# A change to a kernel

A Trainium2 kernel in raw Bass. Each change is traced through the code before it is run; then its result is given, and at the end why.

## The inputs

From the reference program:

~~~python
D_MODEL = 1024
BATCH = 1
SEQ = 256
DEPTH = 2
CHUNK = 64
EPS = 1e-6
N_A = DEPTH // 2
N_B = DEPTH - N_A
A_CHUNK = 128
A_DFF = 2 * D_MODEL
A_GROUPS = 8
A_GROUP_DIM = A_DFF // A_GROUPS
B_HEADS = 16
B_HEAD_DIM = D_MODEL // B_HEADS
N_LEFT_CHUNKS = 8
BAND = (N_LEFT_CHUNKS + 1) * CHUNK
MAX_REL = 256
ATTN_SCALE = B_HEAD_DIM ** -0.5
NEG_INF = -1e30
FFN_HIDDEN = -(-8 * D_MODEL // (3 * 256)) * 256
CONV_CH = D_MODEL // 4
CONV_WIDTH = 31
MOBA_HEADS = 4
MOBA_HEAD_DIM = D_MODEL // 16
MOBA_WIDTH = MOBA_HEADS * MOBA_HEAD_DIM
MOBA_BLOCK = 256
MOBA_TOPK = 3
MOBA_Q_CHUNK = 64
GLA_HEADS = 4
GLA_WIDTH = D_MODEL // 2
GLA_DV = GLA_WIDTH // GLA_HEADS
GLA_DK = GLA_DV // 2
GLA_GATE_RANK = 16
GLA_TAU = 16.0
GLA_CHUNK = 32
MIX_WIDTH = CONV_CH + MOBA_WIDTH + GLA_WIDTH
D_FF = 2816
FFN_CONV_WIDTH = 3
NORM_EPS = 1e-6
NEG_INF_2 = -1e30
COL_A = 2 * CONV_CH
COL_B = 3 * MOBA_WIDTH
COL_C_Q = GLA_HEADS * GLA_DK
COL_C_K = GLA_HEADS * GLA_DK
COL_C_V = GLA_WIDTH
def setup_inputs(seed=0):
    out = dict(first_inputs(seed))
    for name, value in second_inputs(seed + 1).items():
        if name != "x":
            out[name + "_2"] = value
    return out
def setup_inputs(seed=0):
    import zlib
    import numpy as np
    out = dict(_drawn_inputs(seed))
    spreads = {}
    factors = {'a_sgu_norm': 4.077,
     'kv_norm': 6.094,
     'b_norm': 8.0,
     'b_rel_bias': 3.802,
     'conv_b_2': 2.864,
     'conv_ln_b_2': 6.536,
     'ffn_conv_b_2': 3.083}
    for name, (base, spread) in spreads.items():
        noise = np.random.default_rng([zlib.crc32(name.encode()), seed]).standard_normal(out[name].shape)
        drawn = base * np.exp(spread * noise) if base else spread * noise
        out[name] = __import__('jax').numpy.asarray(drawn.astype(out[name].dtype))
    for name, factor in factors.items():
        out[name] = (out[name] * factor).astype(out[name].dtype)
    return out
~~~

## The kernel

This version passes the check below. Parts that the changes do not touch are left out, as marked.

~~~python
from contextlib import ExitStack
import numpy as np
import concourse.bass as bass
from concourse import mybir
P = 128
F32 = mybir.dt.float32
F32R = mybir.dt.float32r
U32 = mybir.dt.uint32
ALU = mybir.AluOpType
ACT = mybir.ActivationFunctionType
AX = mybir.AxisListType
D = 1024
SEQ = 256
M = SEQ // P
KT = D // P
DFF_A = 2 * D
# ... lines 17 to 20 left out
HEADS, DH = 16, 64
# ... lines 22 to 37 left out
U_KVQ = U_DOWN0 + CTF
U_WO = U_KVQ + 12
U_GLU1 = U_WO + 4
# ... lines 41 to 51 left out
def two_blocks_kernel(nc, x_in, stream, cols, bs_col, ws_t, gs_row, fin_row, fin2_row, rel_rows, ffn_cw,
                      conv_w, conv_ln, moba_g, gla_g, gate_w, gate_b, gate_in, out):
    ctx = ExitStack()
    with ctx:
        def sem(name):
            return ctx.enter_context(nc.semaphore(name))
        base = 16512
        def at(name, shape, offset, dt=F32):
            return nc.alloc_sbuf_tensor_at(name, [P] + shape, dt, offset=base + 4 * offset)
        o_raw, o_hi, o_lo = 0, SLOTS * UNIT, 2 * SLOTS * UNIT
        o_x = 3 * SLOTS * UNIT
        o_xh = o_x + M * D
        o_xl = o_xh + KT * SEQ
        o_yh = o_xl + KT * SEQ
        o_yl = o_yh + 22 * SEQ
        o_sc = o_yl + 22 * SEQ
        o_c = o_sc + 9216
        o_sa, o_sb = o_yh + KT * SEQ, o_yl + KT * SEQ
# ... lines 70 to 72 left out
        x = at("x", [M, D], o_x)
        xth = at("xth", [KT, SEQ], o_xh, F32R)
        xtl = at("xtl", [KT, SEQ], o_xl, F32R)
        yth = at("yth", [22 * SEQ], o_yh, F32R)
        ytl = at("ytl", [22 * SEQ], o_yl, F32R)
        yth3 = yth[:, :].rearrange("p (k t) -> p k t", t=SEQ)
        ytl3 = ytl[:, :].rearrange("p (k t) -> p k t", t=SEQ)
# ... lines 80 to 103 left out
        frow = at("frow", [D], o_sc + 4096)
# ... lines 105 to 111 left out
        yy = at("yy", [2, M, 256], o_sc + 1024)
        us = at("us", [2, M, 512], o_sc)
        cv = at("cv", [2, 4, SEQ], o_sc + 2048)
        pr = at("pr", [2, 2, SEQ], o_sc + 4096)
# ... lines 116 to 122 stand in the diff
        hpad = at("hpad", [2, TAPS - 1 + SEQ], o_sc)
        cacc = at("cacc", [2, SEQ], o_sc + 576)
        sgc = at("sgc", [M, 256], o_sc + 1088)
        hc = at("hc", [M, 256], o_sc + 1600)
# ... lines 127 to 159 left out
        acc = [ctx.enter_context(nc.psum_tensor(f"acc{i}", [P, 512], F32)) for i in range(4)]
        tb = [ctx.enter_context(nc.psum_tensor(f"tb{i}", [P, 512], F32)) for i in range(4)]
# ... lines 162 to 166 left out
        n_add, n_tr, n_gm, n_hi, n_lo, n_sq, n_ms, n_r = (
            sem("norm_" + n) for n in ("added", "transposed", "gained", "hi", "lo", "squared", "meaned", "rms"))
        q_gm, q_hi, q_lo = sem("qnorm_gained"), sem("qnorm_hi"), sem("qnorm_lo")
# ... lines 170 to 174 left out
        k_ev, k_tr, k_cp = (sem("kvq_" + n) for n in ("kept", "transposed", "copied"))
        rb_ld, rb_ok = sem("relbias_loaded"), sem("relbias_masked")
        t_s, t_sb, t_mx, t_p, t_rd, t_pt, t_ptc, t_o, t_on = (
            sem("attn_" + n) for n in ("scores", "biased", "max", "exp", "denominator", "p_transposed", "p_kept",
                                       "pv", "normed"))
        w_tr, w_hi, w_lo = (sem("attn_out_" + n) for n in ("transposed", "hi", "lo"))
# ... lines 181 to 194 left out
        x_at0, x_A, x_Am, x_dS, x_St, x_o, x_oc = (
            sem("gla_" + n) for n in ("masked_zeroed", "scores", "scores_masked", "state_inc", "state", "o", "o_kept"))
        x_osq, x_oss, x_oms, x_or, x_on, x_ytr, x_yg, x_yh, x_yl = (
            sem("head_" + n) for n in ("squared", "summed", "meaned", "rms", "normed", "y_transposed", "y_gained",
                                       "y_hi", "y_lo"))
# ... lines 200 to 214 left out
        def pair_bank(pair, m):
            return acc[(pair % 2) * 2 + m]
# ... lines 217 to 219 left out
        PAIR_KVQ = PAIR_DOWN0
        PAIR_WO = PAIR_KVQ
        PAIR_GLU1 = PAIR_WO
        PAIR_DOWN1 = (PAIR_GLU1 + CTF) % 2
        def pair_mix(l):
# ... lines 225 to 230 stand in the diff
            if m == 0:
                eng.wait_ge(m0_done, ct + 1 + 2 * t)
            else:
                eng.wait_ge(unit_used, u + 4 * t)
# ... lines 235 to 239 left out
        OUT_END = {1: U_GLU0, 2: U_KVQ, 3: U_GLU1, 4: U_MIX, 5: gu(0) + 15, 6: gu(1), 7: gu(1) + 15, 8: TOTAL}
        OUT_PAIR = {1: PAIR_OUTA, 2: PAIR_DOWN0, 3: PAIR_WO, 4: PAIR_DOWN1, 5: pair_mix(0), 6: pair_fdown(0),
# ... lines 242 to 260 left out
        def _(pool):
# ... lines 262 to 277 left out
            def root(r):
                pool.wait_ge(n_sq, 2 * r + 2)
                pool.tensor_scalar(ssq(r, 0, 2), ssq(r, 0, 2), 1.0 / D, EPS, ALU.mult, ALU.add).then_inc(n_ms, 1)
# ... lines 281 to 294 left out
            for c in range(HEADS // 2):
                if c == 0:
                    pool.wait_ge(q_lo, 4)
# ... lines 298 to 305 left out
            pool.dma_start(frow[:, :], fin_row.to_broadcast([P, D])).then_inc(f_row, 16)
# ... lines 307 to 315 left out
            for l in range(2):
# ... lines 317 to 321 left out
                pool.wait_ge(n_lo, 4 * (4 + 2 * l) + 4)
# ... lines 323 to 325 left out
                for i in range(POOL_TAPS):
                    dst = ptap if i else cacc2
                    if i > 1:
                        pool.wait_ge(x_pa, (POOL_TAPS - 1) * l + i - 1)
                    pool.tensor_scalar(dst[:, :], hpad[:, 1, i:i + SEQ], cw[:, l, 1, i:i + 1], None,
# ... lines 331 to 341 left out
                if l == 1:
                    pool.wait_ge(f_lo, 2 * CTF)
                    pool.dma_start(frow[:, :], fin2_row.to_broadcast([P, D])).then_inc(f_row, 16)
                root(7 + 2 * l)
        @block.scalar
        def _(act):
# ... lines 348 to 356 left out
            def hi(U, t=0):
                if U >= TOTAL:
                    return
                s = U % SLOTS
                act.wait_ge(raw_ready[s], 16 * (U // SLOTS + 1) + 16 * t)
                if U >= SLOTS:
                    act.wait_ge(unit_used, U - SLOTS + 1 + 4 * t)
                act.activation(whi[:, s, :], raw[:, s, :], ACT.Copy).then_inc(hi_ready, 1)
            def norm_hi(k, q):
                m, c = divmod(q, 2)
                act.wait_ge(n_gm, 4 * k + q + 1)
                act.activation(xth[:, 4 * c:4 * c + 4, m * P:(m + 1) * P],
                               (xg0 if k == 0 else xg)[:, q, :].rearrange("p (k t) -> p k t", t=P),
                               ACT.Copy).then_inc(n_hi, 1)
# ... lines 371 to 376 left out
            def norm(k):
# ... lines 378 to 408 left out
            def spatial_keep(m):
                for b in range(4):
                    act.wait_ge(a_sp, 4 * m + b + 1)
                    act.activation(v_a[:, m, 512 * b:512 * b + 512], tb[b][:, :], ACT.Copy).then_inc(a_spc, 1)
            def gmlp_hi(jj):
                for m in range(M):
                    act.wait_ge(a_tr, 2 * jj + m + 1)
                    act.activation(yth3[:, 4 * jj:4 * jj + 4, m * P:(m + 1) * P],
                                   tb[2 * (jj % 2) + m][:, :].rearrange("p (k t) -> p k t", t=P),
                                   ACT.Copy).then_inc(a_hi, 1)
# ... lines 419 to 439 left out
            norm(1)
            def glu(e, U0, C0, k, pair):
# ... lines 442 to 448 left out
                def keep(j, t=0):
                    act.wait_ge(g_tr, CTF * e + j + 1 + 2 * t)
                    act.activation(yth[:, bass.ds((2 * j + 4 * t) * SEQ, 512)], tb[j % 2][:, :], ACT.Copy).then_inc(g_hi, 1)
# ... lines 452 to 470 left out
            norm(2)
            for q in range(4):
                m, c = divmod(q, 2)
                act.wait_ge(q_gm, q + 1)
                act.activation(yth3[:, 4 * c:4 * c + 4, m * P:(m + 1) * P],
                               xg[:, q, :].rearrange("p (k t) -> p k t", t=P), ACT.Copy).then_inc(q_hi, 1)
            def kvq_keep(j):
                for m in range(M):
                    wait_group(act, C_KVQ + j, U_KVQ + 2 * j + 2, m)
# ... lines 480 to 500 stand in the diff
                    act.wait_ge(t_pt, h + 1)
                    if i >= 2:
                        act.wait_ge(t_o, h - 1)
                    act.activation(pt[:, i % 2, :], banks[i % 2][:, 0:384], ACT.Copy).then_inc(t_ptc, 1)
                def exp(i):
                    h = h0 + i
                    for m in range(M):
                        act.wait_ge(t_mx, 2 * h + m + 1)
                        w = sb[:, i % 2, 0:P] if m == 0 else sb[:, i % 2, P:3 * P]
                        act.activation(w, w, ACT.Exp, bias=stat[:, s0 + 2 * i + m:s0 + 2 * i + m + 1],
# ... lines 511 to 529 stand in the diff
                square(FIN1, m, n_add, 4 * 3 + 2 * m + 2)
            norm(4)
            for m in range(M):
                square(5, m, f_app, m + 1)
            for l in range(2):
                U0, C0, k = gu(l), gc(l), 4 + 2 * l
                r, pair = STATS[k], pair_mix(l)
                if l == 1:
                    norm(6)
                hi(U0 + 2)
                act.wait_ge(x_ld, 48 * (l + 1))
                act.activation(ginh[:, :], gin[:, :], ACT.Copy).then_inc(x_gh, 1)
# ... lines 542 to 548 left out
                for m in range(M):
                    act.activation(g16[:, m, :], tb[0][:, RANK * m:RANK * m + RANK], ACT.Copy,
# ... lines 551 to 553 left out
                act.activation(gT[0:RANK, :], tb[2][0:RANK, 0:SEQ], ACT.Copy).then_inc(x_gTc, 1)
                act.wait_ge(x_ctr, l + 1)
                act.wait_ge(x_pad, l + 1)
                act.activation(hpad[:, :, TAPS - 1:TAPS - 1 + SEQ], tb[1][:, :].rearrange("p (a t) -> p a t", t=SEQ),
                               ACT.Copy).then_inc(x_cpad, 1)
# ... lines 559 to 566 left out
                def keep(j, dst, n=512, func=ACT.Copy, tiles=range(M)):
                    for m in tiles:
                        wait_group(act, C0 + j, U0 + MIX_END[j], m)
                        act.activation(dst[:, m, :], pair_bank(j + pair, m)[:, 0:n], func,
                                       scale=rms(r, m)).then_inc(x_ev, 1)
                act.wait_ge(n_lo, 4 * k + 4)
# ... lines 573 to 577 left out
                act.activation(flat[0], tb[3][:, :], ACT.Copy).then_inc(x_G, 1)
# ... lines 579 to 586 left out
                act.activation(kdt[:, :, :].rearrange("p m c -> p (m c)"), tb[0][:, :], ACT.Copy).then_inc(x_kdc, 1)
# ... lines 588 to 591 left out
                act.activation(mqT[:, :, :].rearrange("p a t -> p (a t)"), tb[1][:, :], ACT.Copy).then_inc(x_mcp, 1)
                act.wait_ge(x_mtr, 2 * l + 2)
                act.activation(mkT[:, :, :].rearrange("p a t -> p (a t)"), tb[2][:, :], ACT.Copy).then_inc(x_mcp, 1)
                keep(4, mv, 256)
                hi(U0 + 11)
                h_exp, h_keep = heads(HEADS + 4 * l, 4, sb2, pt2, 232 + 24 * l, [tb[1], tb[1]])
                h_exp(0)
                def o_keep(b):
                    act.wait_ge(x_o, 2 * l + b + 1)
                    act.activation(og[:, :, :].rearrange("p m (a b d) -> p b (m a) d", b=2, d=DV)[:, b, :, :],
                                   tb[0][:, :].rearrange("p (c d) -> p c d", d=DV), ACT.Copy).then_inc(x_oc, 1)
                o_keep(0)
                h_keep(0)
# ... lines 605 to 611 left out
                act.activation(yth[:, 0:512], ycs[:, :, :].rearrange("p a t -> p (a t)"), ACT.Copy).then_inc(x_yh, 1)
                keep(5, rs, 512, ACT.Silu, (0,))
                h_exp(1)
                keep(5, rs, 512, ACT.Silu, (1,))
                h_keep(1)
                h_exp(2)
                for m in range(M):
                    act.wait_ge(x_yg, 3 * l + 1 + m)
                    act.activation(yth3[:, 4:8, m * P:(m + 1) * P], xg[:, 1 + m, :].rearrange("p (k t) -> p k t", t=P),
                                   ACT.Copy).then_inc(x_yh, 1)
                h_keep(2)
                h_exp(3)
                hi(U0 + 13)
                h_keep(3)
# ... lines 626 to 628 left out
                act.activation(yth[:, 512:1024], xg[:, 0, :], ACT.Copy).then_inc(x_yh, 1)
# ... lines 630 to 652 left out
                def fhi(j, t=0):
                    act.wait_ge(f_pr, CTF * l + j + 1 + 2 * t)
                    act.activation(yth[:, bass.ds((2 * j + 4 * t) * SEQ, 512)],
                                   pr[:, j % 2, :, :].rearrange("p a t -> p (a t)"), ACT.Copy).then_inc(f_hi, 1)
# ... lines 657 to 685 left out
        def _(dve):
            def lo(U, t=0):
                if U >= TOTAL:
                    return
                s = U % SLOTS
                dve.wait_ge(hi_ready, U + 1 + 4 * t)
                dve.tensor_tensor(wlo[:, s, :], raw[:, s, :], whi[:, s, :], ALU.subtract).then_inc(lo_ready, 1)
# ... lines 693 to 705 left out
            def norm_lo(k, q):
# ... lines 707 to 709 left out
                dve.tensor_tensor(xtl[:, s[0], s[1]],
                                  (xg0 if k == 0 else xg)[:, q, :].rearrange("p (k t) -> p k t", t=P),
                                  xth[:, s[0], s[1]], ALU.subtract).then_inc(n_lo, 1)
            def norm(k):
# ... lines 714 to 730 left out
            norm(0)
# ... lines 732 to 742 left out
            def gate_lo(jj):
                for m in range(M):
                    s = slice(4 * jj, 4 * jj + 4), slice(m * P, (m + 1) * P)
                    dve.wait_ge(a_hi, 2 * jj + m + 1)
                    dve.tensor_tensor(ytl3[:, s[0], s[1]], tb[2 * (jj % 2) + m][:, :].rearrange("p (k t) -> p k t", t=P),
                                      yth3[:, s[0], s[1]], ALU.subtract).then_inc(a_lo, 1)
# ... lines 749 to 776 left out
            norm(1)
# ... lines 778 to 806 left out
            norm(2)
            for q in range(4):
                if q == 0:
                    dve.wait_ge(n_lo, 12)
                gain(q, 7, xg).then_inc(q_gm, 1)
            for q in range(4):
                m, c = divmod(q, 2)
                s = slice(4 * c, 4 * c + 4), slice(m * P, (m + 1) * P)
                dve.wait_ge(q_hi, q + 1)
                dve.tensor_tensor(ytl3[:, s[0], s[1]], xg[:, q, :].rearrange("p (k t) -> p k t", t=P),
# ... lines 817 to 836 stand in the diff
                    h = h0 + i
                    dve.wait_ge(t_p, 2 * h + 2)
                    rd = stat[:, s0 + 4 * n + 2 * i:s0 + 4 * n + 2 * i + 2]
                    dve.reciprocal(rd, stat[:, s0 + 2 * n + 2 * i:s0 + 2 * n + 2 * i + 2]).then_inc(t_rd, 1)
                    dve.wait_ge(t_rd, h + 1)
                    dve.wait_ge(t_o, h + 1)
                    dve.tensor_tensor(dst(i), o_banks[i % 2].rearrange("p (m d) -> p m d", d=DH),
                                      rd.unsqueeze(2).to_broadcast([P, M, DH]), ALU.mult).then_inc(t_on, 1)
                def begin(i):
                    h = h0 + i
                    dve.wait_ge(t_s, h + 1)
                    if i >= 2:
                        dve.wait_ge(t_pt, h - 1)
                    b = bias(i)
                    dve.scalar_tensor_tensor(sb[:, i % 2, 0:P], s_banks[i % 2][:, 0:P], scale, b[:, P:2 * P],
                                             ALU.mult, ALU.add)
                    dve.scalar_tensor_tensor(sb[:, i % 2, P:3 * P], s_banks[i % 2][:, P:3 * P], scale, b,
                                             ALU.mult, ALU.add).then_inc(t_sb, 1)
                    dve.wait_ge(t_sb, h + 1)
                    for m, w in enumerate((sb[:, i % 2, 0:P], sb[:, i % 2, P:3 * P])):
                        dve.tensor_reduce(stat[:, s0 + 2 * i + m:s0 + 2 * i + m + 1], w, AX.X, ALU.max,
                                          negate=True).then_inc(t_mx, 1)
                return begin, finish
            def rel(i):
# ... lines 861 to 882 stand in the diff
                dve.wait_ge(n_r, r + 1)
                dve.wait_ge(f_row, 16 * (e + 1))
                for m in range(M):
                    dve.scalar_tensor_tensor(x[:, m, :], x[:, m, :], rms(r, m), frow[:, :], ALU.mult,
# ... lines 887 to 890 left out
            norm(4)
            for l in range(2):
                U0, k = gu(l), 4 + 2 * l
                r, pair = STATS[k], pair_mix(l)
                if l == 1:
                    norm(6)
# ... lines 897 to 987 left out
                begin, finish = heads(HEADS + 4 * l, 4, sb2, 232 + 24 * l, lambda i: cmask[:, :],
# ... lines 989 to 1026 left out
                for m in range(M):
                    s = slice(4, 8), slice(m * P, (m + 1) * P)
                    dve.wait_ge(x_yh, 4 * l + 2 + m)
                    dve.tensor_tensor(ytl3[:, s[0], s[1]], xg[:, 1 + m, :].rearrange("p (k t) -> p k t", t=P),
                                      yth3[:, s[0], s[1]], ALU.subtract).then_inc(x_yl, 1)
# ... lines 1032 to 1036 left out
                dve.wait_ge(t_on, HEADS + 4 * l + 4)
# ... lines 1038 to 1057 left out
                def taps10(j, t=0):
                    dve.wait_ge(f_t0, CTF * l + j + 1 + 2 * t)
                    for tap, s in ((1, f_t1), (0, f_t2)):
                        back = 2 - tap
                        for a in range(4):
                            src = tb[2 * (j % 2) + a // 2][:, (a % 2) * SEQ:(a % 2 + 1) * SEQ - back]
                            dst = cv[:, j % 2, a, back:SEQ]
# ... lines 1065 to 1106 left out
        def _(pe):
# ... lines 1108 to 1111 left out
            def in_group(o, m, U, t=0, a=xth, b=xtl, norm=None, count=0, mid=None, hooks={}):
                for half in range(2):
# ... lines 1114 to 1116 left out
                    if norm is not None:
                        pe.wait_ge(norm, count + 2 * m + half + 1)
                    for kk in range(4):
                        kt = 4 * half + kk
# ... lines 1121 to 1130 left out
            def turn(o, i, n=P):
                return pe.transpose(o, i, ident[0:n, 0:n])
            def norm_turn(k, q, after=None, count=0):
                m, c = divmod(q, 2)
                if after is not None:
                    pe.wait_ge(after, count)
# ... lines 1137 to 1139 left out
            def out_product(k, U, n, pair, y0, ready, between=None, order=None, hooks={}):
                for j in range(n):
                    s = (U + j) % SLOTS
                    pe.wait_ge(lo_ready, U + j + 1)
                    ready(j)
                    for q in range(4):
                        m, c = divmod(q, 2)
                        if j == 0:
                            ready(("bank", m))
                        for kk in range(2):
                            kt = y0 + 2 * (order[j] if order else j) + kk
                            ts = slice(m * P, (m + 1) * P)
                            ws = slice(1024 * kk + 512 * c, 1024 * kk + 512 * c + 512)
                            mm = split3(out_bank(pair, m, c)[:, :], yth3[:, kt, ts], ytl3[:, kt, ts], whi[:, s, ws],
                                        wlo[:, s, ws], j == 0 and kk == 0, j == n - 1 and kk == 1)
                        if q == 3:
                            mm.then_inc(unit_used, 1)
                        elif j == n - 1:
                            mm.then_inc(out_group, 1)
                        if (j, q) in hooks:
                            hooks[j, q]()
                        if j == n - 1 and k not in (4, 8):
                            if q == 2:
                                norm_turn(k, 0, n_add, 4 * (k - 1) + 1)
                            if q == 3:
                                norm_turn(k, 1, n_add, 4 * (k - 1) + 2)
                                norm_turn(k, 2, n_add, 4 * (k - 1) + 3)
                    if between is not None:
                        between(j)
            def last_turn(k):
                return lambda: norm_turn(k, 3, n_add, 4 * (k - 1) + 4)
# ... lines 1171 to 1185 left out
            def gmlp_turn(jj):
                for m in range(M):
# ... lines 1188 to 1192 left out
                    for i in range(4):
                        mm = turn(tb[2 * (jj % 2) + m][:, i * P:(i + 1) * P], ug[:, jj % 2, m, i * P:(i + 1) * P])
                    mm.then_inc(a_tr, 1)
            for j in range(8):
                for m in range(M):
                    if j >= 2:
                        pe.wait_ge(a_ev, 2 * (j - 2) + m + 1)
                    in_group(pair_bank(j + PAIR_IN, m)[:, :], m, U_IN + 2 * j, norm=n_lo if j == 0 else None)
# ... lines 1201 to 1208 left out
            def out_a_ready(j):
                if isinstance(j, tuple):
                    pe.wait_ge(a_ev, 14 + 2 * j[1] if j[1] == 0 else 16)
                elif j % 2 == 0:
                    pe.wait_ge(a_lo, 2 * (j // 2) + 2)
            out_product(1, U_OUTA, 8, PAIR_OUTA, 0, out_a_ready, lambda j: gmlp_turn(3) if j == 0 else None)
            def glu(e, U0, k, pair):
                def glu_turn(j, t=0):
# ... lines 1217 to 1219 left out
                    for m in range(M):
                        for i in range(2):
                            mm = turn(tb[j % 2][:, i * SEQ + m * P:i * SEQ + (m + 1) * P],
                                      yy[:, j % 2, m, i * P:(i + 1) * P])
                    mm.then_inc(g_tr, 1)
                def step(j, t=0):
                    for m in range(M):
                        if j >= 2:
                            pe.wait_ge(g_mul, 2 * CTF * e + 2 * (j - 2) + m + 1 + 4 * t)
                        in_group(pair_bank(j + pair, m)[:, :], m, U0 + 2 * j, t, norm=n_lo if j == 0 else None,
                                 count=4 * k, mid=last_turn(k) if j == 0 and m == 0 else None)
# ... lines 1231 to 1238 left out
            def glu_ready(e):
                def ready(j):
                    if isinstance(j, tuple):
                        pe.wait_ge(g_mul, 2 * CTF * e + 2 * CTF - 2 * (1 - j[1]))
                    else:
                        pe.wait_ge(g_lo, CTF * e + j + 1)
# ... lines 1245 to 1272 stand in the diff
                    if i >= 2:
                        pe.wait_ge(t_on if shared else t_sb, h - 1)
                    p, c = slice(DH * (i % 2), DH * (i % 2) + DH), i // 2
                    pe.matmul(s_banks[i % 2][:, 0:P], q[p, c, 0:P], kk[p, c, 0:P], start=True, stop=True)
                    pe.matmul(s_banks[i % 2][:, P:3 * P], q[p, c, P:2 * P], kk[p, c, :], start=True,
                              stop=True).then_inc(t_s, 1)
                def p_turn(i):
                    h = h0 + i
                    pe.wait_ge(t_p, 2 * h + 2)
                    if i >= 2 or (i and p_banks[0] is p_banks[1]):
                        pe.wait_ge(t_ptc, h if p_banks[0] is p_banks[1] else h - 1)
                    for n3 in range(3):
                        mm = turn(p_banks[i % 2][:, n3 * P:(n3 + 1) * P], sb[:, i % 2, n3 * P:(n3 + 1) * P])
                    mm.then_inc(t_pt, 1)
                def pv(i):
                    h = h0 + i
                    pe.wait_ge(t_ptc, h + 1)
                    if i >= 2:
                        pe.wait_ge(t_on, h - 1)
                    o = o_banks[i % 2]
                    pe.matmul(o[:, 0:DH], pt[:, i % 2, 0:P], v(0, i), start=True, stop=True)
                    pe.matmul(o[:, DH:2 * DH], pt[:, i % 2, P:2 * P], v(0, i), start=True, stop=False)
# ... lines 1295 to 1325 stand in the diff
                norm_turn(4, q, f_app, q // 2 + 1)
            for l in range(2):
                U0, k = gu(l), 4 + 2 * l
                pair = pair_mix(l)
                def step(j, m0={}, m1={}, end=None):
                    for m in range(M):
# ... lines 1332 to 1336 left out
                        in_group(pair_bank(j + pair, m)[:, :], m, U0 + MIX_END[j] - 2, norm=n_lo if j == 0 else None,
                                 count=4 * k, mid=last_turn(k) if j == 0 and m == 0 and l else None,
                                 hooks=m1 if m else m0)
# ... lines 1340 to 1343 left out
                for m in range(M):
                    for kt in range(KT):
                        ts, ws = slice(m * P, (m + 1) * P), slice(RANK * kt, RANK * kt + RANK)
                        mm = split3(tb[0][:, RANK * m:RANK * m + RANK], xth[:, kt, ts], xtl[:, kt, ts], ginh[:, ws],
                                    ginl[:, ws], kt == 0, kt == KT - 1)
                mm.then_inc(x_g16, 1)
                def conv_turn():
                    for m in range(M):
                        pe.wait_ge(x_gated, 2 * l + m + 1)
                        for a in range(2):
                            mm = turn(tb[1][:, a * SEQ + m * P:a * SEQ + (m + 1) * P], hc[:, m, a * P:(a + 1) * P])
                    mm.then_inc(x_ctr, 1)
                def gate_turn():
                    pe.wait_ge(x_g16c, 2 * l + 2)
                    for m in range(M):
                        mm = turn(tb[2][0:RANK, m * P:(m + 1) * P], g16[:, m, :])
                    mm.then_inc(x_gT, 1)
                def qk_turn():
                    pe.wait_ge(x_ev, 10 * l + 2)
                    pe.wait_ge(x_cpad, l + 1)
                    for z in range(2):
                        for a in range(2):
                            for m in range(M):
                                mm = turn(tb[1 + z][:, a * SEQ + m * P:a * SEQ + (m + 1) * P],
# ... lines 1368 to 1383 left out
                def kd_turn():
                    pe.wait_ge(x_kd, l + 1)
                    for m in range(M):
                        for a in range(2):
                            mm = turn(tb[0][:, m * 256 + a * P:m * 256 + (a + 1) * P], dG[:, a, m * P:(m + 1) * P])
# ... lines 1389 to 1411 left out
                def mqk_turn():
                    pe.wait_ge(x_ev, 10 * l + 6)
                    pe.wait_ge(x_Am, 2 * l + 2)
                    for z in range(2):
                        for a in range(2):
                            for m in range(M):
                                mm = turn(tb[1 + z][:, a * SEQ + m * P:a * SEQ + (m + 1) * P],
# ... lines 1419 to 1453 left out
                def y_turn(m):
                    pe.wait_ge(x_on2, 2 * l + m + 1)
                    if m:
                        pe.wait_ge(x_yg, 3 * l + 1)
                    for i in range(4):
                        mm = turn(tb[0][:, i * P:(i + 1) * P], og[:, m, i * P:(i + 1) * P])
                    mm.then_inc(x_ytr, 1)
# ... lines 1461 to 1467 left out
                h_s, h_t, h_v = heads(HEADS + 4 * l, 4, mqT, mkT, sb2, pt2, lambda m, i: mv[:, m, DH * i:DH * i + DH],
                                      tb[2:4], [tb[1], tb[1]], [tb[2][:, 384:512], tb[3][:, 384:512]], shared=True)
                def all_of(*parts):
                    def run():
                        for f, a in parts:
                            f(*a)
                    return run
                step(1, m0={3: gate_turn}, end=conv_turn, m1={3: logits})
                step(2, end=cumsum, m1={3: qk_turn})
                step(3, m0={5: kd_turn}, end=all_of((gla_scores, (0,)), (gla_scores, (1,))),
                     m1={5: lambda: state_inc(0)})
# ... lines 1479 to 1481 left out
                for m in range(M):
                    pe.wait_ge(x_ev, 10 * l + 2 + m + 1)
                    for kt in range(KT):
                        ts, ws = slice(m * P, (m + 1) * P), slice(256 * kt, 256 * kt + 256)
                        mm = split3(pair_bank(4 + pair, m)[:, 0:256], xth[:, kt, ts], xtl[:, kt, ts], whi[:, s, ws],
                                    wlo[:, s, ws], kt == 0, kt == KT - 1)
                        if m == 0 and kt == 3:
# ... lines 1489 to 1494 left out
                def first_scores():
                    pe.wait_ge(x_mcp, 2 * l + 2)
                    h_s(0)
                def second_scores():
                    pe.wait_ge(x_sl, 2 * l + 2)
                    h_s(1)
                def first_pv():
                    pe.wait_ge(x_ev, 10 * l + 8)
                    h_v(0)
                step(5, m0={1: lambda: state_inc(5), 3: all_of((state_inc, (6,)), (first_scores, ())),
                            5: all_of((ln_turn, ()), (gla_out, (0,)))},
                     end=lambda: h_t(0),
                     m1={1: all_of((gla_out, (1,)), (ln_back, ())), 5: all_of((first_pv, ()), (second_scores, ()))})
                h_s(2)
# ... lines 1509 to 1513 left out
                out_product(k + 1, U0 + 11, 4, pair, 0, mix_ready, order=MIX_ORDER, hooks={
                    (0, 0): lambda: h_t(1), (0, 1): all_of((h_v, (1,)), (y_turn, (0,))), (0, 2): lambda: y_turn(1),
                    (0, 3): all_of((h_s, (3,)), (h_t, (2,))), (1, 0): lambda: h_v(2),
                    (1, 1): lambda: pe.wait_ge(x_yl, 4 * l + 3), (1, 2): lambda: h_t(3), (1, 3): lambda: h_v(3),
                    (2, 2): mo_turn})
                U1 = U0 + 15
                def ffn_turn(j, t=0):
# ... lines 1521 to 1523 left out
                    for a in range(4):
                        for m in range(M):
                            mm = turn(tb[2 * (j % 2) + a // 2][:, (a % 2) * SEQ + m * P:(a % 2) * SEQ + (m + 1) * P],
                                      us[:, j % 2, m, a * P:(a + 1) * P])
                    mm.then_inc(f_tr, 1)
                def fstep(j, t=0):
                    for m in range(M):
                        if j >= 2:
                            pe.wait_ge(f_ev, 2 * CTF * l + 2 * (j - 2) + m + 1 + 4 * t)
                        in_group(pair_bank(j + pair, m)[:, :], m, U1 + 2 * j, t, norm=n_lo if j == 0 else None,
                                 count=4 * (k + 1), mid=last_turn(k + 1) if j == 0 and m == 0 else None)
# ... lines 1535 to 1546 left out
                out_product(k + 2, U1 + 2 * CTF, CTF, pair_fdown(l), 0, ffn_ready,
                            lambda j: ffn_turn(CTF - 1) if j == 0 else None)
def _in_units(w, parts):
    units = []
    for cols in parts:
        block = np.concatenate([w[:, a:a + n] for a, n in cols], axis=1).reshape(KT, P, -1)
        if block.shape[2] == 512:
            for half in range(2):
                units.append(block[4 * half:4 * half + 4].transpose(1, 0, 2).reshape(P, UNIT))
        else:
            units.append(block.transpose(1, 0, 2).reshape(P, UNIT))
    return units
def _out_units(w):
    return list(w.reshape(-1, 2, P, D).transpose(0, 2, 1, 3).reshape(-1, P, UNIT))
# ... lines 1561 to 1565 left out
def kernel(x, a_norm, a_w_in, a_sgu_norm, a_w_spatial, a_b_spatial, a_w_out, kv_norm, w_kv, b_norm, b_w_q,
           b_rel_bias, b_w_o, ffn_norm, ffn_w_gate_up, ffn_w_down, final_norm, norm_mix_g_2, w_in_2, conv_w_2,
           conv_b_2, conv_ln_g_2, conv_ln_b_2, moba_out_g_2, gla_gate_w_2, gla_gate_b_2, gla_out_g_2, w_out_2,
           norm_ffn_g_2, ffn_w_up_2, ffn_conv_w_2, ffn_conv_b_2, ffn_w_down_2, final_g_2):
    import concourse.bacc as bacc
    from concourse.bass_utils import run_bass_kernel_spmd
    A = np.asarray
# ... lines 1573 to 1580 stand in the diff
    for l in range(2):
        w_out = _out_units(A(w_out_2)[l])
        units += _in_units(A(w_in_2)[l], mix) + [w_out[i] for i in MIX_ORDER]
        units += _in_units(A(ffn_w_up_2)[l], _gate_up(CTF)) + _out_units(A(ffn_w_down_2)[l])
    assert len(units) == TOTAL
    gains = [A(a_norm)[0], A(ffn_norm)[0], A(kv_norm), A(ffn_norm)[1], A(norm_mix_g_2)[0], A(norm_ffn_g_2)[0],
             A(norm_mix_g_2)[1], A(b_norm)[0], A(norm_ffn_g_2)[1]]
    fw, fb = A(ffn_conv_w_2), A(ffn_conv_b_2)
    taps = np.concatenate([fw, fb[:, None, :]], axis=1)
    taps = taps.reshape(2, 4, 2, CTF, 2, P).transpose(5, 0, 3, 2, 4, 1).reshape(P, 2, CTF * 16)
    cw = np.concatenate([A(conv_w_2), A(conv_b_2)[:, None, :]], axis=1)
    arrays = {
        "x_in": A(x)[0],
        "stream": np.stack(units),
        "cols": _tiles(np.stack(gains)),
        "bs_col": A(a_b_spatial)[0].T,
        "ws_t": A(a_w_spatial)[0].transpose(2, 0, 1),
        "gs_row": A(a_sgu_norm),
        "fin_row": A(final_norm)[None],
        "fin2_row": A(final_g_2)[None],
        "rel_rows": A(b_rel_bias)[0][:, MAX_REL + P + np.arange(P)[:, None] - np.arange(SEQ)[None, :]].transpose(1, 0, 2),
        "ffn_cw": taps,
        "conv_w": cw.reshape(2, 32, 2, P).transpose(3, 0, 2, 1),
        "conv_ln": np.stack([A(conv_ln_g_2), A(conv_ln_b_2)]).reshape(2, 2, 2, P).transpose(3, 1, 2, 0),
        "moba_g": _tiles(A(moba_out_g_2)),
        "gla_g": _tiles(A(gla_out_g_2)),
        "gate_w": A(gla_gate_w_2),
        "gate_b": A(gla_gate_b_2)[:, None, :],
        "gate_in": A(w_in_2)[:, :, 2304:2320].reshape(2, KT, P, RANK).transpose(0, 2, 1, 3).reshape(2, P, KT * RANK),
# ... lines 1610 to 1616 left out
    out = nc.dram_tensor("out_0", (SEQ, D), F32, kind="ExternalOutput").ap()
    two_blocks_kernel(nc, out=out, **args)
    r = run_bass_kernel_spmd(nc, [sent], core_ids=[0])
    return np.asarray(r.results[0]["out_0"]).reshape(1, SEQ, D)
~~~

## The check

Each version is built for the chip and then run in the instruction-level simulator with its race detector on. The run must end, and the outputs must be finite and agree with the reference within bounds. A version can fail by a data race, a semaphore race, a deadlock, NaN or inf, wrong values, a read of memory that it has not written, or a refusal by the build. The simulator fills memory that was never written with NaN and refuses most reads of bytes that still belong to an earlier tile.

## Change 1, to the kernel above

~~~diff
--- before.py
+++ after.py
@@ -116,7 +116,7 @@
         kT = at("kT", [KT, SEQ], o_sc)
         qT = at("qT", [KT, SEQ], o_sc + 2048)
         vt = at("vt", [M, D], o_sc + 4096)
-        st = at("st", [M, 512], o_sc + 6144)
+        st = at("st", [M, 512], o_yh + 16 * SEQ)
         sb1 = at("sb1", [2, 384], o_sc + 6144)
         pt1 = at("pt1", [2, 384], o_sc + 6912)
         rb = at("rb", [2, 2, SEQ], o_sc + 7680)
@@ -225,6 +225,7 @@
             return (PAIR_DOWN1 + l) % 2
         def pair_fdown(l):
             return (pair_mix(l) + CTF) % 2
+        KQ_BANK = [(tb[0], tb[1]), (tb[2], tb[3]), (tb[3], tb[3]), (tb[0], tb[1])]
         def out_bank(pair, m, c):
             return acc[((m + pair) % 2) * 2 + c]
         def wait_group(eng, ct, u, m, t=0):
@@ -480,21 +481,14 @@
                     if j == 0 and m == 0:
                         act.wait_ge(n_r, STATS[2] + 1)
                         act.wait_ge(q_lo, 4)
-                    if j in (2, 3):
-                        o = vt[:, m, 512 * (j - 2):512 * (j - 2) + 512]
+                    if j % 3 == 1:
+                        o = vt[:, m, 512 * (j // 3):512 * (j // 3) + 512]
                     else:
-                        i = j if j < 2 else j - 2
+                        i = (0, 0, 1, 2, 0, 3)[j]
                         if i:
                             act.wait_ge(k_tr, 2 * (i - 1) + m + 1)
                         o = st[:, m, :]
                     act.activation(o, pair_bank(j + PAIR_KVQ, m)[:, :], ACT.Copy, scale=rms(STATS[2], m)).then_inc(k_ev, 1)
-            hi(U_KVQ + 2)
-            hi(U_KVQ + 3)
-            for j in range(1, 6):
-                kvq_keep(j - 1)
-                hi(U_KVQ + 2 * j + 2)
-                hi(U_KVQ + 2 * j + 3)
-            kvq_keep(5)
             def heads(h0, n, sb, pt, s0, banks):
                 def keep(i):
                     h = h0 + i
@@ -511,19 +505,53 @@
                                        accum_out=stat[:, s0 + 2 * n + 2 * i + m:s0 + 2 * n + 2 * i + m + 1]
                                        ).then_inc(t_p, 1)
                 return exp, keep
-            h_exp, h_keep = heads(0, HEADS, sb1, pt1, 136, acc[2:4])
-            for i in range(HEADS):
-                h_exp(i)
-                if i:
-                    h_keep(i - 1)
-            h_keep(HEADS - 1)
-            for b in range(4):
+            def y_hi(b):
                 act.wait_ge(w_tr, b + 1)
                 m, c = b % 2, b // 2
                 act.activation(yth3[:, 8 + 4 * c:12 + 4 * c, m * P:(m + 1) * P],
-                               tb[b][:, :].rearrange("p (k t) -> p k t", t=P), ACT.Copy).then_inc(w_hi, 1)
-            for j in range(4):
-                hi(U_WO + j + 2)
+                               tb[2 + m][:, :].rearrange("p (k t) -> p k t", t=P), ACT.Copy).then_inc(w_hi, 1)
+            h_exp, h_keep = heads(0, HEADS, sb1, pt1, 136, [tb[2], tb[2]])
+            hi(U_KVQ + 2)
+            hi(U_KVQ + 3)
+            for j in range(1, 4):
+                kvq_keep(j - 1)
+                hi(U_KVQ + 2 * j + 2)
+                hi(U_KVQ + 2 * j + 3)
+            h_exp(0)
+            h_keep(0)
+            h_exp(1)
+            kvq_keep(3)
+            hi(U_KVQ + 10)
+            h_keep(1)
+            h_exp(2)
+            h_keep(2)
+            h_exp(3)
+            hi(U_KVQ + 11)
+            h_keep(3)
+            h_exp(4)
+            h_keep(4)
+            h_exp(5)
+            kvq_keep(4)
+            hi(U_KVQ + 12)
+            h_keep(5)
+            h_exp(6)
+            hi(U_KVQ + 13)
+            h_keep(6)
+            h_exp(7)
+            h_keep(7)
+            kvq_keep(5)
+            y_hi(0)
+            y_hi(1)
+            for i in range(8, HEADS):
+                h_exp(i)
+                if i > 8:
+                    h_keep(i - 1)
+                if i in (9, 11, 13):
+                    hi(U_WO + 2 + (i - 9) // 2)
+            h_keep(HEADS - 1)
+            y_hi(2)
+            y_hi(3)
+            hi(U_WO + 5)
             norm(3)
             glu(1, U_GLU1, C_GLU1, 3, PAIR_GLU1)
             for m in range(M):
@@ -817,20 +845,11 @@
                                   yth3[:, s[0], s[1]], ALU.subtract).then_inc(q_lo, 1)
             lo(U_KVQ + 2)
             lo(U_KVQ + 3)
-            def kq_copy(i):
-                dst, c = (kT, i) if i < 2 else (qT, i - 2)
-                for m in range(M):
-                    dve.wait_ge(k_tr, 2 * i + m + 1)
-                    dve.tensor_copy(dst[:, 4 * c:4 * c + 4, m * P:(m + 1) * P],
-                                    tb[2 * (i % 2) + m][:, :].rearrange("p (k t) -> p k t", t=P)).then_inc(k_cp, 1)
-            for j in range(1, 6):
-                lo(U_KVQ + 2 * j + 2)
-                lo(U_KVQ + 2 * j + 3)
-                if j in (1, 2):
-                    kq_copy(j - 1)
-                if j == 5:
-                    kq_copy(2)
-            kq_copy(3)
+            def kq_copy(i, m):
+                dst, c = (qT, kT)[i % 2 == 0], i // 2
+                dve.wait_ge(k_tr, 2 * i + m + 1)
+                dve.tensor_copy(dst[:, 4 * c:4 * c + 4, m * P:(m + 1) * P],
+                                KQ_BANK[i][m][:, :].rearrange("p (k t) -> p k t", t=P)).then_inc(k_cp, 1)
             def heads(h0, n, sb, s0, bias, dst, s_banks, o_banks):
                 scale = float(DH) ** -0.5
                 def finish(i):
@@ -861,22 +880,61 @@
                 dve.wait_ge(rb_ok, i // 2 + 1)
                 return rb[:, (i // 2) % 2, i % 2, :]
             qTo = qT[:, :, :].rearrange("p c (m d) -> p c m d", d=P)
-            begin, finish = heads(0, HEADS, sb1, 136, rel,
-                                  lambda i: qTo[:, i // 2, :, DH * (i % 2):DH * (i % 2) + DH],
-                                  acc[0:2], [tb[0][:, 0:P], tb[1][:, 0:P]])
-            for i in range(HEADS):
-                begin(i)
-                if i:
-                    finish(i - 1)
-            finish(HEADS - 1)
-            for b in range(4):
+            def y_lo(b):
                 m, c = b % 2, b // 2
                 s = slice(8 + 4 * c, 12 + 4 * c), slice(m * P, (m + 1) * P)
                 dve.wait_ge(w_hi, b + 1)
-                dve.tensor_tensor(ytl3[:, s[0], s[1]], tb[b][:, :].rearrange("p (k t) -> p k t", t=P),
+                dve.tensor_tensor(ytl3[:, s[0], s[1]], tb[2 + m][:, :].rearrange("p (k t) -> p k t", t=P),
                                   yth3[:, s[0], s[1]], ALU.subtract).then_inc(w_lo, 1)
-            for j in range(4):
-                lo(U_WO + j + 2)
+            begin, finish = heads(0, HEADS, sb1, 136, rel,
+                                  lambda i: qTo[:, i // 2, :, DH * (i % 2):DH * (i % 2) + DH],
+                                  tb[0:2], [tb[0][:, 384:512], tb[1][:, 384:512]])
+            lo(U_KVQ + 4)
+            lo(U_KVQ + 5)
+            kq_copy(0, 0)
+            kq_copy(0, 1)
+            lo(U_KVQ + 6)
+            lo(U_KVQ + 7)
+            lo(U_KVQ + 8)
+            kq_copy(1, 0)
+            kq_copy(1, 1)
+            begin(0)
+            lo(U_KVQ + 9)
+            begin(1)
+            finish(0)
+            lo(U_KVQ + 10)
+            begin(2)
+            kq_copy(2, 0)
+            finish(1)
+            begin(3)
+            kq_copy(2, 1)
+            finish(2)
+            lo(U_KVQ + 11)
+            begin(4)
+            finish(3)
+            begin(5)
+            finish(4)
+            lo(U_KVQ + 12)
+            begin(6)
+            finish(5)
+            lo(U_KVQ + 13)
+            begin(7)
+            finish(6)
+            finish(7)
+            kq_copy(3, 0)
+            kq_copy(3, 1)
+            y_lo(0)
+            y_lo(1)
+            for i in range(8, HEADS):
+                begin(i)
+                if i > 8:
+                    finish(i - 1)
+                if i in (10, 12, 14):
+                    lo(U_WO + 2 + (i - 10) // 2)
+            finish(HEADS - 1)
+            y_lo(2)
+            y_lo(3)
+            lo(U_WO + 5)
             norm(3)
             glu(1, U_GLU1, 3, PAIR_GLU1)
             def apply(r, e):
@@ -1245,28 +1303,25 @@
                 return ready
             turn0 = glu(0, U_GLU0, 1, PAIR_GLU0)
             out_product(2, U_DOWN0, CTF, PAIR_DOWN0, 0, glu_ready(0), lambda j: turn0(CTF - 1) if j == 0 else None)
-            def kvq_turn(i):
-                j = i if i < 2 else i + 2
-                for m in range(M):
-                    pe.wait_ge(k_ev, 2 * j + m + 1)
-                    if i == 0:
-                        pe.wait_ge(q_gm, 4)
-                    if i >= 2:
-                        pe.wait_ge(k_cp, 2 * (i - 2) + m + 1)
-                    for n in range(4):
-                        mm = turn(tb[2 * (i % 2) + m][:, n * P:(n + 1) * P], st[:, m, n * P:(n + 1) * P])
-                    mm.then_inc(k_tr, 1)
-            for j in range(6):
+            def kvq_turn(i, m):
+                pe.wait_ge(k_ev, 2 * (0, 2, 3, 5)[i] + m + 1)
+                if i == 0:
+                    pe.wait_ge(q_gm, 4)
+                elif i == 2:
+                    pe.wait_ge(k_cp, 2 * i + m)
+                elif i == 3:
+                    pe.wait_ge(t_on, 7 + m)
+                for n in range(4):
+                    mm = turn(KQ_BANK[i][m][:, n * P:(n + 1) * P], st[:, m, n * P:(n + 1) * P])
+                mm.then_inc(k_tr, 1)
+            def kvq_step(j, m0={}, m1={}):
                 for m in range(M):
                     if j >= 2:
                         pe.wait_ge(k_ev, 2 * (j - 2) + m + 1)
-                    a, b = (xth, xtl) if j < 4 else (yth3, ytl3)
+                    a, b = (yth3, ytl3) if j % 3 == 2 else (xth, xtl)
                     in_group(pair_bank(j + PAIR_KVQ, m)[:, :], m, U_KVQ + 2 * j, a=a, b=b,
-                             norm=n_lo if j == 0 else q_lo if j == 4 else None, count=8 if j == 0 else 0,
-                             mid=last_turn(2) if j == 0 and m == 0 else None)
-                    if m == 0 and j in (1, 2, 5):
-                        kvq_turn(j - 1 if j < 3 else 2)
-            kvq_turn(3)
+                             norm=n_lo if j == 0 else q_lo if j == 2 else None, count=8 if j == 0 else 0,
+                             mid=last_turn(2) if j == 0 and m == 0 else None, hooks=m1 if m else m0)
             def heads(h0, n, q, kk, sb, pt, v, s_banks, p_banks, o_banks, shared=False):
                 def scores(i):
                     h = h0 + i
@@ -1295,31 +1350,60 @@
                     pe.matmul(o[:, DH:2 * DH], pt[:, i % 2, 2 * P:3 * P], v(1, i), start=False,
                               stop=True).then_inc(t_o, 1)
                 return scores, p_turn, pv
+            h_s, h_t, h_v = heads(0, HEADS, qT, kT, sb1, pt1, lambda m, i: vt[:, m, DH * i:DH * i + DH],
+                                  tb[0:2], [tb[2], tb[2]], [tb[0][:, 384:512], tb[1][:, 384:512]], shared=True)
+            def beside(p):
+                def run():
+                    i = p // 2
+                    if p == 0:
+                        pe.wait_ge(k_cp, 4)
+                    if p % 2 == 0:
+                        if i < 8:
+                            h_s(i)
+                        if 1 <= i <= 8:
+                            h_t(i - 1)
+                    elif 1 <= i <= 8:
+                        h_v(i - 1)
+                    if p in (5, 7):
+                        kvq_turn(2, (p - 5) // 2)
+                return run
+            kvq_step(0)
+            kvq_step(1, m0={7: lambda: (kvq_turn(0, 0), kvq_turn(0, 1))})
+            kvq_step(2)
+            kvq_step(3, m0={7: lambda: (kvq_turn(1, 0), kvq_turn(1, 1))}, m1={3: beside(0), 5: beside(1), 7: beside(2)})
+            for j in (4, 5):
+                kvq_step(j, *({kt: beside(8 * j - 29 + 4 * m + kt // 2) for kt in (1, 3, 5, 7)} for m in range(M)))
+            qTo = qT[:, :, :].rearrange("p c (m d) -> p c m d", d=P)
+            def y_turn(b):
+                m, c = b % 2, b // 2
+                pe.wait_ge(t_on, 8 * c + 8)
+                for i in range(4):
+                    mm = turn(tb[2 + m][:, i * P:(i + 1) * P], qTo[:, 4 * c + i, m, :])
+                mm.then_inc(w_tr, 1)
+            y_turn(0)
+            y_turn(1)
+            kvq_turn(3, 0)
+            kvq_turn(3, 1)
             pe.wait_ge(k_cp, 8)
-            pe.wait_ge(k_ev, 12)
-            scores, p_turn, pv = heads(0, HEADS, qT, kT, sb1, pt1, lambda m, i: vt[:, m, DH * i:DH * i + DH],
-                                       acc[0:2], acc[2:4], [tb[0][:, 0:P], tb[1][:, 0:P]])
-            scores(0)
-            for i in range(HEADS):
-                if i + 1 < HEADS:
-                    scores(i + 1)
-                p_turn(i)
-                if i:
-                    pv(i - 1)
-            pv(HEADS - 1)
-            qTo = qT[:, :, :].rearrange("p c (m d) -> p c m d", d=P)
-            pe.wait_ge(t_on, HEADS)
-            for b in range(4):
-                m, c = b % 2, b // 2
-                for i in range(4):
-                    mm = turn(tb[b][:, i * P:(i + 1) * P], qTo[:, 4 * c + i, m, :])
-                mm.then_inc(w_tr, 1)
+            h_s(8)
             def wo_ready(j):
                 if isinstance(j, tuple):
-                    pe.wait_ge(t_ptc, HEADS)
+                    pe.wait_ge(k_ev, 12)
                 elif j % 2 == 0:
                     pe.wait_ge(w_lo, 2 * (j // 2) + 2)
-            out_product(3, U_WO, 4, PAIR_WO, 8, wo_ready)
+            def beside_out(i):
+                def run():
+                    if i + 1 < HEADS:
+                        h_s(i + 1)
+                    h_t(i)
+                    if i > 8:
+                        h_v(i - 1)
+                    if i == HEADS - 1:
+                        h_v(i)
+                        y_turn(2)
+                        y_turn(3)
+                return run
+            out_product(3, U_WO, 4, PAIR_WO, 8, wo_ready, hooks={(i // 4, i % 4): beside_out(8 + i) for i in range(8)})
             turn1 = glu(1, U_GLU1, 3, PAIR_GLU1)
             out_product(4, U_DOWN1, CTF, PAIR_DOWN1, 0, glu_ready(1), lambda j: turn1(CTF - 1) if j == 0 else None)
             for q in range(4):
@@ -1573,8 +1657,9 @@
     units = _in_units(A(a_w_in)[0], [[(512 * j, 512)] for j in (4, 5, 6, 7, 0, 1, 2, 3)])
     units += _out_units(A(a_w_out)[0])
     units += _in_units(A(ffn_w_gate_up)[0], _gate_up(CTF)) + _out_units(A(ffn_w_down)[0])
-    units += _in_units(A(w_kv), [[(512 * j, 512)] for j in range(4)])
-    units += _in_units(A(b_w_q)[0], [[(0, 512)], [(512, 512)]])
+    for j in range(2):
+        units += _in_units(A(w_kv), [[(512 * j, 512)], [(D + 512 * j, 512)]])
+        units += _in_units(A(b_w_q)[0], [[(512 * j, 512)]])
     units += _out_units(A(b_w_o)[0])
     units += _in_units(A(ffn_w_gate_up)[1], _gate_up(CTF)) + _out_units(A(ffn_w_down)[1])
     mix = [[(0, 512)], [(1280, 512)], [(1792, 512)], [(512, 512)], [(1024, 256)], [(2320, 512)]]
~~~

### Trace

1. Hunks in order.
- `st` moves from `o_sc + 6144` to `o_yh + 16 * SEQ` (`yth` tiles 16 to 19).
- `KQ_BANK` is added: transposes 0 to 3 go to tb0/tb1, tb2/tb3, tb3/tb3, tb0/tb1.
- ACT: `kvq_keep` gets a new column order (j=1,4 go to `vt`). `y_hi` uses tb[2+m]. Keeps, `hi`, `h_exp` and `h_keep` are interleaved, with P transposes in tb2.
- DVE: `kq_copy(i, m)` and `y_lo`; scores in tb[0:2], outputs in columns 384:512; `begin`/`finish`/`lo` are interleaved.
- PE: `kvq_turn(i, m)` and `kvq_step` with hooks; `heads(... shared=True)`; `beside(p)`, `y_turn`, `beside_out(i)` as hooks of `out_product(3, ...)`.
- Host: units are ordered K0, V0, Q0, K1, V1, Q1.

2. Host order against the code. j=0..5 are K0 V0 Q0 K1 V1 Q1. `a, b = (yth3, ytl3) if j % 3 == 2` picks j=2,5 as Q. `j % 3 == 1` sends j=1 to `vt` columns 0:512 and j=4 to 512:1024. `(0, 0, 1, 2, 0, 3)[j]` numbers K0,Q0,K1,Q1 as 0..3, and `(qT, kT)[i % 2 == 0]` gives kT for 0 and 2. These agree.

3. `st` in `yth` tiles 16 to 19: does `out_product(2, ...)` still read them? It reads tiles 0 to 21. `kvq_keep(0)` waits for a matmul group issued after that product, and the Trainium skill's TensorE page says matmuls start and complete in program order. That read is closed. `st` holds 2*512 floats, 4 tiles, ending at tile 20 of 22. What else sits beside `o_sa` is in omitted lines. Reuse of `st`: `act.wait_ge(k_tr, 2 * (i - 1) + m + 1)` matches the turn order, so it closes.

4. Aliases in scratch: `vt` 4096..6144, `sb1` 6144..6912, `pt1` 6912..7680. They are disjoint, and `st` no longer covers `sb1`, so `begin(0)` may run while `st` is live.

5. Bank reuse in the first half. `h_s(0)` writes tb0 after `pe.wait_ge(k_cp, 4)`, so copies 0 and 1 are done. `kvq_turn(2,1)` writes tb3 after `k_cp` 5, which is copy (2,0). `kvq_turn(3,m)` waits `t_on` 7+m, that is finish(6) for tb0 and finish(7) for tb1. `y_turn(0)` in tb2 follows h_v(7), which waited `t_ptc` 8. `y_turn(1)` in tb3 waits `t_on` 8, and finish(7) stands behind `kq_copy(2, 1)` in the VectorE strict FIFO. All close.

6. Are q values overwritten too soon? finish(0) writes qT chunk 0 over all partitions. It waits `t_o` 1 from h_v(0) at p=3, and h_s(1) is at p=2. It closes.

7. First-half schedule. `8 * j - 29 + 4 * m + kt // 2` gives p=3..10 for j=4 and 11..18 for j=5. At even p=2i: h_s(i), h_t(i-1); at odd p=2i+1: h_v(i-1).
- First trip: p=0 h_s(0); p=2 h_s(1), h_t(0); p=3 h_v(0); p=4 h_s(2), h_t(1).
- h_s(2) waits `t_on` >= 1. finish(0) needs `t_o` 1, already issued at p=3. DVE order is begin(0), lo 9, begin(1), finish(0), with `t_s` 2 from p=2. It proceeds.
- Middle: p=8 h_s(4) waits `t_on` 3; h_v(2) was at p=7. DVE reaches finish(2) after begin(3) and copy (2,1), whose turn was also at p=7. Proceeds.
- Last: p=14 h_s(7) waits `t_on` 6; h_v(5) at p=13. p=16 h_t(7), p=17 h_v(7).

8. Could a `hi` block this? `hi(U_KVQ + 13)` stands before `h_keep(6)`, and h_v(6) at p=15 (step 5, m=1, kt=1) needs `t_ptc` 7. The `hi` waits for `unit_used` of U_KVQ + 14 - SLOTS. With four slots that is U_KVQ + 10, complete after step 4. With three slots it would need unit 10, normally used up only later in that pass. SLOTS is in an omitted line. The question stays open and the verdict need not use it.

9. Between halves. `y_turn(0)` waits `t_on` 8, met by finish(7). `kvq_turn(3, m)` waits `k_ev` 11 and 12; keep(5) waits `k_tr` 5 and 6, both issued. Then `pe.wait_ge(k_cp, 8)` and `h_s(8)`, which waits `t_on` >= 7. tb2 is rewritten by h_t(8) only after `t_p` 18, and exp(8) follows `y_hi(1)` on ACT, while begin(8) follows `y_lo(1)` on DVE. No race there.

10. Second-half hooks: `{(i // 4, i % 4): beside_out(8 + i) for i in range(8)}` puts heads 8..15 at (0,0) to (1,3). Is y_turn(2..3) issued before the n_add waits at j=3? Yes, at (1,3), and `wo_ready(2)` waits `w_lo` 4 after it. That part is well placed.

11. Trip by trip. Hook (0,0) runs `beside_out(8)`: h_s(9) waits `t_on` >= 8, met; h_t(8) waits `t_p` 18, then increments `t_pt`. `if i > 8: h_v(i - 1)` is false, so no h_v here.

Hook (0,1) runs `beside_out(9)` in the order `h_s(i + 1)`, `h_t(i)`, `h_v(i - 1)`: h_s(10), h_t(9), h_v(8). h_s(10) meets `if i >= 2: pe.wait_ge(t_on if shared else t_sb, h - 1)` with shared=True and h=10: it needs `t_on` >= 9.

12. Who makes `t_on` 9? Each finish increments it once: finish(0..7) leave 8, and finish(8) makes 9. finish(8) executes `dve.wait_ge(t_o, h + 1)`, so `t_o` >= 9. `t_o` increments once per pv: h_v(0..7) give 8, and the ninth is h_v(8). h_v(8) is issued on PE after h_s(10), in the same hook. No earlier call exists: `beside` stops at h_v(7), and hook (0,0) has none.

So PE waits at h_s(10) for `t_on` 9; DVE, after begin(8) and begin(9), waits in finish(8) for `t_o` 9; the only supplier is behind PE's own wait. PE executes its waits in program order, and the reorder window of the Trainium skill's TensorE page covers only pulling LDWEIGHTS ahead, not a matmul past a semaphore wait.

13. Is the first half a counter-example? No: there h_v(i-2) stands at p=2i-1, before h_s(i) at p=2i. The removed loop issued scores(i + 1) before pv(i - 1) too, but unshared, waiting `t_sb`, which begin supplies. The new hooks keep that old order and take the `t_on` wait.

14. Weighing. Values, aliases and banks trace correctly up to hook (0,1) of the output product, apart from the slot count left open in step 8, which could only stall earlier. The cycle PE h_s(10) -> DVE finish(8) -> PE h_v(8) holds on every schedule, and no race or wrong value was found before it. The forecast is a hang: PE stops with `t_on` at 8 and DVE with `t_o` at 8.

Verdict before the run: it deadlocks (chance of passing: 2 in 100).

### Result

The version deadlocked.

~~~text
DeadlockException: Deadlock detected!
simulate(): machine quiescent with 18 timeline(s) still parked — deadlock:
  Core 0: DVE waits for PE, PE waits for DVE.
  The program has branches, so an instruction said to be still to come may never run.
  Core 0: DVE is stuck at I-2595 (TensorTensor, kernel.py:862): attn_pv (Sem157) is 8 and must be >= 9. PE I-5863 (Matmult, kernel.py:1350) would add 1, but comes 9 instructions after I-5852, where PE is stuck; 15 more instructions would add to it.
  Core 0: PE is stuck at I-5852 (Matmult, kernel.py:1331): attn_normed (Sem158) is 8 and must be >= 9. DVE I-2595 (TensorTensor, kernel.py:862) would add 1, but DVE is stuck at it; 15 more instructions would add to it.
  Core 0: ACT is stuck at I-998 (Activation, kernel.py:504): attn_max (Sem152) is 20 and must be >= 21. DVE I-2602 (TensorReduce, kernel.py:876) would add
~~~

## Trying a fix

Steps 11 and 12 found it: PE's `attn_normed` 8 of 9 is h_s(10)'s wait, DVE's `attn_pv` 8 of 9 is finish(8)'s, and ACT's cut line shows exp(10) following. In `beside_out`, `h_v(i - 1)` must precede `h_s(i + 1)`, which shares its bank.

~~~diff
--- before.py
+++ after.py
@@ -1394,9 +1394,9 @@
             def beside_out(i):
                 def run():
+                    if i > 8:
+                        h_v(i - 1)
                     if i + 1 < HEADS:
                         h_s(i + 1)
                     h_t(i)
-                    if i > 8:
-                        h_v(i - 1)
                     if i == HEADS - 1:
                         h_v(i)
~~~

Hook (0,1) now issues h_v(8), so finish(8) can raise `t_on` to 9 for h_s(10); every later head repeats this. h_v(8) needs `t_ptc` 9, supplied by keep(8) after h_t(8) and exp(9), whose scores come from hook (0,0). finish(8) still follows h_s(9), so head 9's q is read first. Counts are unchanged. The remaining risk is a fault hidden behind the hang, such as the left-out waits before `frow` overwrites `vt`; it weighs little. Chance of passing: 86 in 100.

The patched version passed the check.

The run confirms that issuing `h_v(i - 1)` ahead of `h_s(i + 1)` ends the deadlock, and that no second fault shows in the simulator; the patched version was not run on a chip. The patch cures the fault and keeps the `t_on` wait. It gives up no overlap: `h_s(i + 1)` needs that pv's result through `t_on`, and `h_t(i)` already waits for the same `t_ptc` count as `h_v(i - 1)`. No other printed place needs mending.

## Why change 1 failed

An engine cannot get past a wait when what is needed to meet it, directly or through another engine's wait, stands behind that wait on its own queue; the rule comes from the program order of the code. The kernel before the change also issued scores before pv, but with `shared` false: it waited on `t_sb`, which `begin` raises without that pv. A chip would hang too: the debugging page of the Trainium skill lists unsatisfiable semaphore waits as a cause of hangs. Not run on a chip.

The trace in hindsight. Steps 11 and 12 decided it, and they hold. Step 13 rightly set the first half apart. Step 8 left the slot count open because `SLOTS` is not printed; the stop at h_s(10), past the first half, settles that `hi(U_KVQ + 13)` did not block it. Step 3 left the neighbours of `o_sa` to omitted lines; the patched version keeps the new `st` address and passed, so the simulator found no clash there.

To carry over. When a pipeline of scores, transposes and pv is re-interleaved by hand and its scores now wait on the output's semaphore, check for each new call order that pv of head h-2 is issued before scores of head h, in every section separately.
